# A change to a kernel

A Trainium2 kernel in Tile. Each change is traced through the code before it is run; then its result is given, and at the end why.

## The inputs

From the reference program:

~~~python
D_MODEL = 1024
BATCH = 1
SEQ = 512
DEPTH = 2
N_MIXERS = 2
N_GLA_LAYERS = (DEPTH + 1) // 2
N_ATTN_LAYERS = DEPTH // 2
GRID_W = 64
GLA_HEADS = 4
GLA_KEY_DIM = D_MODEL // 2
GLA_VAL_DIM = D_MODEL
GLA_DK = GLA_KEY_DIM // GLA_HEADS
GLA_DV = GLA_VAL_DIM // GLA_HEADS
GLA_GATE_RANK = 16
GLA_GATE_NORMALIZER = 16.0
GLA_CHUNK = 64
GLA_IN_DIM = 2 * GLA_KEY_DIM + 2 * GLA_VAL_DIM + 2 * GLA_GATE_RANK
ATTN_HEAD_DIM = 128
ATTN_Q_HEADS = D_MODEL // ATTN_HEAD_DIM
ATTN_KV_HEADS = 2
ATTN_GROUP = ATTN_Q_HEADS // ATTN_KV_HEADS
ATTN_QKV_DIM = (ATTN_Q_HEADS + 2 * ATTN_KV_HEADS) * ATTN_HEAD_DIM
QUERY_BLOCK = 128
ROPE_THETA = 10000.0
ROPE_PAIRS_PER_AXIS = ATTN_HEAD_DIM // 4
D_FF = 2816
CONV_WIDTH = 3
NORM_EPS = 1e-6
kernel_name = 'hybrid_gla_gqa2drope_convffn_encoder'
_drawn_inputs = setup_inputs
def setup_inputs(seed: int = 0) -> dict:
    key = jax.random.key(seed)
    ks = jax.random.split(key, 20)
    nrm = lambda k, shape, s: jax.random.normal(k, shape, jnp.float32) * s
    NG, NA = N_GLA_LAYERS, N_ATTN_LAYERS
    return {
        'x': nrm(ks[0], (BATCH, SEQ, D_MODEL), 1.0),
        'norm_mix': 1.0 + nrm(ks[1], (DEPTH, D_MODEL), 0.01),
        'norm_ffn': 1.0 + nrm(ks[2], (DEPTH, D_MODEL), 0.01),
        'gla_w_in': nrm(ks[3], (NG, D_MODEL, GLA_IN_DIM), D_MODEL ** -0.5),
        'gla_w_gate_up_f': nrm(ks[4], (NG, GLA_GATE_RANK, GLA_KEY_DIM), GLA_GATE_RANK ** -0.5),
        'gla_b_gate_f': nrm(ks[5], (NG, GLA_KEY_DIM), 0.1),
        'gla_w_gate_up_b': nrm(ks[6], (NG, GLA_GATE_RANK, GLA_KEY_DIM), GLA_GATE_RANK ** -0.5),
        'gla_b_gate_b': nrm(ks[7], (NG, GLA_KEY_DIM), 0.1),
        'gla_norm': 1.0 + nrm(ks[8], (NG, GLA_DV), 0.01),
        'gla_w_out': nrm(ks[9], (NG, GLA_VAL_DIM, D_MODEL), GLA_VAL_DIM ** -0.5),
        'attn_w_qkv': nrm(ks[10], (NA, D_MODEL, ATTN_QKV_DIM), D_MODEL ** -0.5),
        'attn_q_norm': 1.0 + nrm(ks[11], (NA, ATTN_HEAD_DIM), 0.01),
        'attn_k_norm': 1.0 + nrm(ks[12], (NA, ATTN_HEAD_DIM), 0.01),
        'attn_w_out': nrm(ks[13], (NA, ATTN_Q_HEADS * ATTN_HEAD_DIM, D_MODEL),
                          (ATTN_Q_HEADS * ATTN_HEAD_DIM) ** -0.5),
        'ffn_w_up': nrm(ks[14], (DEPTH, D_MODEL, 2 * D_FF), D_MODEL ** -0.5),
        'ffn_w_conv': nrm(ks[15], (DEPTH, CONV_WIDTH, 2 * D_FF), CONV_WIDTH ** -0.5),
        'ffn_b_conv': nrm(ks[16], (DEPTH, 2 * D_FF), 0.01),
        'ffn_w_down': nrm(ks[17], (DEPTH, D_FF, D_MODEL), D_FF ** -0.5),
    }
def setup_inputs(seed=0):
    import zlib
    import numpy as np
    out = dict(_drawn_inputs(seed))
    spreads = {}
    factors = {'norm_mix': 4.313,
     'norm_ffn': 5.795,
     'gla_b_gate_f': 2.853,
     'gla_b_gate_b': 2.903,
     'gla_norm': 8.0,
     'attn_q_norm': 38.552,
     'attn_k_norm': 45.035,
     'ffn_b_conv': 16.48}
    for name, (base, spread) in spreads.items():
        noise = np.random.default_rng([zlib.crc32(name.encode()), seed]).standard_normal(out[name].shape)
        drawn = base * np.exp(spread * noise) if base else spread * noise
        out[name] = __import__('jax').numpy.asarray(drawn.astype(out[name].dtype))
    for name, factor in factors.items():
        out[name] = (out[name] * factor).astype(out[name].dtype)
    return out
~~~

## The kernel

This version passes the check below. Parts that the changes do not touch are left out, as marked.

~~~python
import collections
from contextlib import ExitStack
import concourse.bass as bass
from concourse import mybir
from concourse._compat import with_exitstack
from concourse.masks import make_identity, make_lower_triangular
F32 = mybir.dt.float32
F32R = mybir.dt.float32r
U8 = mybir.dt.uint8
AF = mybir.ActivationFunctionType
ALU = mybir.AluOpType
P = 128
S = 512
D = 1024
KC = D // P
NT = S // P
EPS = 1e-6
GH, DK, DV = 4, 128, 256
CHUNK = 64
QH, HD = 8, 128
DFF = 2816
FC = DFF // P
SEG_BANKS = (("acc", "acc", "pt", "pt"), ("s", "s", "acc", "acc"), ("acc", "pt", "pt", "s"), ("s", "acc", "acc", "acc"))
GATE_STEPS, GATE_LAG = (1, 3, 5, 7, 10, 12, 15, 17), 2
LAGS = (5, 7)
Q_STEPS = {1: (0, (4,) * 4), 2: (4, (3, 3, 2, 2, 2, 2, 2)), 3: (11, (2,) * 8)}
Q_READY = {1: (4, (3, 3, 2, 1, 1, 0, 1)), 2: (11, (3, 2, 2, 1, 1, 1, 0, 1)), 3: (19, (3, 2, 2, 1, 1, 1, 0, 1))}
O_STEPS = (23, 25, 27, 29, 31, 32, 33, 34, 35, 36, 37, 38)
NQ, NPART = 4, 2
PLAIN = ([(c, k) for c in range(4) for k in range(16, 20)] + [(c, k) for c in range(4) for k in (20, 21)]
         + [(c, k) for c in range(4, 8) for k in range(16, 22)])
DOWN_AFTER = {9: 0, 17: 1}
PC_NORM = 0
PC_BG = PC_NORM + 32
PC_QK = PC_BG + 8
PC_N = PC_QK + 4
# ... lines 37 to 57 left out
):
    nc = tc.nc
    pe, act, dve, pool, sync = nc.tensor, nc.scalar, nc.vector, nc.gpsimd, nc.sync
    mm = pe.matmul
    cp = ctx.enter_context(tc.tile_pool(name="cp", bufs=1))
    sp = ctx.enter_context(tc.tile_pool(name="sp", bufs=1))
    pp = ctx.enter_context(tc.tile_pool(name="pp", bufs=1, space=bass.MemoryType.PSUM))
    uid = [0]
    def nm(s):
        uid[0] += 1
        return f"{s}{uid[0]}"
    PS = {"acc": 3, "s": 2, "pt": 2, "po": 1}
    def bank(tag, n):
        return pp.tile([P, S], F32, tag=tag, bufs=PS[tag], name=nm(n))
    def pair(tag, bufs, dt, n):
        return sp.tile([P, 2 * S], dt, tag=tag, bufs=bufs, name=nm(n))
    def big(dt, n):
        return pair("g", 22, dt, n)
    def tmp(tag, n, w=S):
        return sp.tile([P, w], F32, tag=tag, bufs={"u": 4, "t": 6, "sq": 3}[tag], name=nm(n))
    def tiny(w, n, tag="tiny"):
        return sp.tile([P, 8], F32, tag=tag, bufs={"tiny": 36, "tiny2": 4}[tag], name=nm(n))[:, :w]
    x = [cp.tile([P, S], F32, name=f"x{c}") for c in range(KC)]
    prm = cp.tile([P, PC_N], F32, name="prm")
    class Weights:
        def __init__(self):
            self.todo, self.made, self.raw, self.by_dma, self.pending = [], {}, {}, [], []
            self.sums, self.last, self.fine = {}, None, []
        def add(self, src, strips=None, pieces=2):
            for i in strips or range(src.shape[0]):
                self.todo += [(src, i, h) for h in range(pieces)]
                if pieces > 2:
                    self.sums[id(src), i] = {}
        def make(self, key):
            src, i, h = key
            if h == 0 and (id(src), i) not in self.raw:
                t = sp.tile([P, 4 * S], F32, tag="raw", bufs=2, name=nm("raw"))
# ... lines 95 to 111 left out
        def summed(self, raw, sums, h):
# ... lines 113 to 125 left out
            else:
# ... lines 127 to 129 left out
                hi, lo = (sp.tile([P, S], F32R, tag="sq", bufs=3, name=nm(n)) for n in ("wh4", "wl4"))
# ... lines 131 to 133 left out
            if h == 1:
                t = sp.tile([P, 4 * S], F32R, tag="ring", bufs=1, name=nm("ring"))
# ... lines 136 to 146 left out
        def flush(self):
            for lo, r in self.pending:
                pool.dma_start(lo.bitcast(F32), r, accum_op=ALU.add)
            self.pending = []
        def split(self, hi, lo, r, pieces, first):
            n = 2 * S // pieces
            for q in range(pieces):
                sl = slice(q * n, (q + 1) * n)
                if first and q == 0:
                    dve.tensor_copy(hi[:, sl], r[:, sl])
                else:
                    act.activation(hi[:, sl], r[:, sl], AF.Copy)
                dve.tensor_tensor(lo[:, sl], r[:, sl], hi[:, sl].bitcast(F32), ALU.subtract)
        def half(self, src, n, ahead=1):
            return self.piece(src, n // 2, n % 2, ahead)
        def piece(self, src, i, h, ahead):
            key = (id(src), i, h)
            self.flush()
            while key not in self.made:
                self.make(self.todo.pop(0))
            self.ahead(ahead - len(self.made) + 1)
            return self.made.pop(key)
        def ahead(self, n):
            while self.todo and n > 0:
                self.make(self.todo.pop(0))
                n -= 1
    W = Weights()
    up = [w_up[i] for i in range(2)]
    down_w = [w_down[i] for i in range(2)]
    def add_ffn(layer):
        first = 0
        for m, part in DOWN_AFTER.items():
            W.add(up[layer], range(first, m + 1))
            W.add(down_w[layer], range(part * NQ, (part + 1) * NQ), 4)
            at = len(W.todo) - 4 * NQ - 1
            W.todo[at : at + 2] = W.todo[at + 1], W.todo[at]
            first = m + 1
        W.add(up[layer], range(first, FC))
        W.add(down_w[layer], range(NPART * NQ, down_w[layer].shape[0]))
# ... lines 186 to 195 left out
    raw = [sp.tile([P, 4 * S], F32, tag="raw", bufs=2, name=f"first{i}") for i in range(2)]
# ... lines 197 to 203 left out
    identr = cp.tile([P, P], F32R, name="ident")
    dve.tensor_copy(identr, eye)
    ident = identr.bitcast(F32)
# ... lines 207 to 212 left out
    halfneg = cp.tile([P, 8], F32, name="halfneg")
    dve.tensor_copy(halfneg, warm[:, :8])
    ones = cp.tile([P, 1], F32, name="ones")
    dve.memset(ones, 1.0 / D)
    bd = cp.tile([P, 2], F32, name="bd")
    dve.memset(bd, 0.0)
    dve.memset(bd[0:64, 0:1], 1.0 / HD)
    dve.memset(bd[64:128, 1:2], 1.0 / HD)
    def rsqrt_eps(src, w, n, scale=None, tag="tiny"):
        t = tiny(w, n, tag)
        if scale is None:
            dve.tensor_scalar(t, src, EPS, None, ALU.add)
        else:
            dve.tensor_scalar(t, src, scale, EPS, ALU.mult, ALU.add)
        r = tiny(w, n, tag)
        pool.tensor_tensor(r, t, halfneg[:, :w], ALU.pow)
        return r
    def bcast_rows(cols):
        ps = bank("po", "bc")
        for j in range(NT):
            pe.transpose(ps[:, j * P : (j + 1) * P], cols[j], ident)
        return ps
    class Norm:
        def __init__(self, idx):
            self.idx = idx
            self.ss = None
            self.hl = [None] * KC
            self.done = 0
        def chunk(self, c, late=False):
            self.high(c)
            self.low(c)
            if not late:
                self.square(c)
        def weight(self, c):
            return prm[:, PC_NORM + self.idx * KC + c : PC_NORM + self.idx * KC + c + 1]
        def high(self, c):
            t = pair("xhl", 8, F32R, "xhl")
            act.activation(t[:, :S], x[c], AF.Copy, scale=self.weight(c))
            self.hl[c] = (t[:, :S], t[:, S:])
        def low(self, c):
            hi, lo = self.hl[c]
            dve.scalar_tensor_tensor(lo, x[c], self.weight(c), hi.bitcast(F32), ALU.mult, ALU.subtract)
        def square(self, c):
            q = tmp("sq", "sq")
            act.activation(q, x[c], AF.Square)
            if self.ss is None:
                self.ss = q
            else:
                dve.tensor_tensor(self.ss, self.ss, q, ALU.add)
            self.done += 1
        def tokens(self):
            assert self.done == KC
            ps = bank("po", "ms")
            for j in range(NT):
                mm(ps[:, j : j + 1], self.ss[:, j * P : (j + 1) * P], ones, start=True, stop=True)
            self.ms = ps[:, :NT]
            r = rsqrt_eps(self.ms, NT, "rtok")
            self.rtok = cp.tile([P, NT], F32, name=nm("rtok"))
            dve.tensor_copy(self.rtok, r)
        def rows(self):
            b = bcast_rows([self.rtok[:, j : j + 1].to_broadcast([P, P]) for j in range(NT)])
            self.R = sp.tile([P, S], F32, tag="R", bufs=1, name=nm("R"))
            dve.tensor_copy(self.R, b)
    def mm3(ps, wh, wl, mh, ml, start, stop):
        mm(ps, wh, mh, start=start, stop=False)
        mm(ps, wh, ml, start=False, stop=False)
        mm(ps, wl, mh, start=False, stop=stop)
    def feature_steps(wh, wl, hl, ps):
        for k in range(KC):
            sl = slice(k * P, (k + 1) * P)
            mm3(ps, wh[:, sl], wl[:, sl], *hl[k], k == 0, k == KC - 1)
            if k == 2:
                W.flush()
            yield
    def feature_tile(*a):
        for _ in feature_steps(*a):
            pass
    def token_steps(src, i0, hl, ps, width, per_half):
        for hf in range(KC // per_half):
            wh, wl = W.half(src, i0 + hf)
            late = src is w_vg and i0 > 0 and hf == 0
            for kk in range(per_half):
                todo = [(kk, j, i) for j in range(NT - late) for i in range(3)]
                if late and kk == 1:
                    todo += [(k, NT - 1, i) for k in range(2) for i in range(3)]
                if src is w_vg and i0 + hf * per_half + kk < 2:
                    todo.sort(key=lambda a: a[2])
                for a, j, i in todo:
                    k, sl = hf * per_half + a, slice(a * width, (a + 1) * width)
                    mm(ps[j][:, :width], hl[k][i == 2][:, j * P : (j + 1) * P], (wl if i == 1 else wh)[:, sl],
                       start=k == 0 and i == 0, stop=k == KC - 1 and i == 2)
                if kk == 1:
                    W.flush()
                yield
    def token_tiles(*a):
        for _ in token_steps(*a):
            pass
    def out_steps(src, hl, nxt):
        pss, ws = {}, {}
        def part(ng, ks):
            if ng not in pss:
                pss[ng] = [bank("s" if ng % 2 else "acc", "op") for _ in range(2)]
            for k in ks:
                hf, kk = divmod(k, 4)
                if (ng, hf) not in ws:
                    ws[ng, hf] = W.half(src, ng * 2 + hf)
                wh, wl = ws[ng, hf]
                for i, (wt, mv) in enumerate(((wh, hl[k][0]), (wh, hl[k][1]), (wl, hl[k][0]))):
                    for n in range(2):
                        sl = slice((kk * 2 + n) * P, (kk * 2 + n + 1) * P)
                        mm(pss[ng][n], wt[:, sl], mv, start=k == 0 and i == 0, stop=k == KC - 1 and i == 2)
                W.flush()
                yield
        def end(ng):
            for n in range(2):
                c = ng * 2 + n
                dve.tensor_tensor(x[c], x[c], pss[ng][n], ALU.add)
                nxt.chunk(c)
        yield from part(0, range(6))
        yield from part(1, range(6))
        for ng in range(2):
            yield from part(ng, (6, 7))
            end(ng)
        for ng in (2, 3):
            yield from part(ng, range(KC))
            end(ng)
    def gla(norm, nxt):
        norm.high(0)
        W.make(W.todo.pop(0))
        norm.low(0)
        for c in range(1, KC):
            norm.chunk(c, late=True)
        gc = big(F32, "gconst")
        mfull = gc[:, 0 : S + 1]
        gnw = gc[:, 640 : 640 + DV]
        v = [big(F32, "v") for _ in range(NT)]
        g = [big(F32, "g") for _ in range(NT)]
        def seg(i, between=None):
            ps = [bank(tag, "vg") for tag in SEG_BANKS[i]]
            for n, _ in enumerate(token_steps(w_vg, i * 4, norm.hl, ps, S, 2)):
                if between is not None:
                    between(n)
            return ps
        def seg_out(ps, dst, h):
            for j in range(NT):
                o = dst[j][:, h * S : (h + 1) * S]
                r = norm.rtok[:, j : j + 1]
                dve.tensor_scalar(o, ps[j], r, None, ALU.mult)
        ps = seg(0)
        for c in range(KC):
# ... lines 363 to 367 left out
        smask = cp.tile([P, P], U8, name="smask")
        tri = gc[:, 896 : 896 + P]
        make_lower_triangular(nc, tri, val=1.0, diag=False)
        dve.tensor_copy(smask, tri)
        cw = cp.tile([P, 2 * 2 * FC * 4], F32, name="cw")
        rraw = sp.tile([P, KC * 32], F32, tag="sq", bufs=3, name="rraw")
        sync.dma_start(rraw, w_r)
        rw = pair("wh", 3, F32R, "rw")
        rv = rraw.rearrange("p (k o c) -> p k o c", k=KC, o=1)
        rw4 = rw.rearrange("p (k o c) -> p k o c", k=KC, o=4)
        act.activation(rw4[:, :, 0:3, :], rv.to_broadcast([P, KC, 3, 32]), AF.Copy)
        dve.tensor_tensor(rw4[:, :, 3:4, :], rv, rw4[:, :, 0:1, :].bitcast(F32), ALU.subtract)
        graw = sp.tile([P, 4 * S], F32, tag="raw", bufs=2, name="graw")
        for i in range(4):
            sync.dma_start(graw[i * 32 : (i + 1) * 32, : 2 * S], w_gate)
        gst = big(F32R, "gst")
        act.activation(gst, graw[:, : 2 * S], AF.Copy)
        pool.tensor_tensor(gst[64:96, :], graw[64:96, : 2 * S], gst[64:96, :].bitcast(F32), ALU.subtract)
        rp = bank("acc", "rp")
        for k in range(KC):
            for i in range(2):
                mm(rp, rw[:, k * P : (k + 1) * P], norm.hl[k][i], start=k == 0 and i == 0, stop=k == KC - 1 and i == 1)
        norm.rows()
        rf = tmp("t", "rf")
        dve.tensor_tensor(rf, rp, norm.R, ALU.mult)
        rst = sp.tile([P, S], F32R, tag="t", bufs=6, name="rst")
        act.activation(rst, rf, AF.Copy)
        dve.tensor_tensor(rst[32:64, :], rf[32:64, :], rst[32:64, :].bitcast(F32), ALU.subtract)
        EK, FK = {}, {}
        act.preload_act_table_set("natural_log_exp_and_others")
        def gate(n):
            h, d = divmod(n, 2)
            z = bank("po", "z")
            col = (d * GH + h) * P
            mm(z, gst[:, col : col + P], rst, start=True, stop=True)
            b = prm[:, PC_BG + d * GH + h : PC_BG + d * GH + h + 1]
            a = tmp("u", "ga")
            act.activation(a, z, AF.Abs, bias=b)
            m = tmp("t", "gm")
            dve.tensor_scalar(m, z, b, 0.0, ALU.add, ALU.min)
            act.activation(a, a, AF.Exp, scale=-1.0)
            act.activation(a, a, AF.Ln, bias=1.0)
            dve.tensor_tensor(m, m, a, ALU.subtract)
            yield
            a3 = a.rearrange("p (s t) -> p s t", t=P)
            fk, t1 = tiny(4, "fk"), tiny(4, "t1")
            if d == 0:
                dve.tensor_tensor_scan(a, mfull[:, 0:S], m, 0.0, ALU.mult, ALU.add)
                first, second, halves = a[:, 63::P], a[:, 127::P], a3[:, :, :CHUNK]
                here, there = slice(0, 3), slice(1, 4)
            else:
                dve.tensor_tensor_scan(a[:, ::-1], mfull[:, 1 : S + 1][:, ::-1], m[:, ::-1], 0.0,
                                       ALU.mult, ALU.add)
                first, second, halves = a[:, 64::P], a[:, 0::P], a3[:, :, CHUNK:]
                here, there = slice(1, 4), slice(0, 3)
            dve.tensor_copy(t1, first)
            dve.tensor_tensor(fk[:, here], second[:, here], t1[:, there], ALU.add)
            dve.tensor_tensor(halves, halves, t1.rearrange("p (s o) -> p s o", o=1).to_broadcast([P, NT, CHUNK]),
                              ALU.subtract)
            e = big(F32, "ek")
            act.activation(e[:, :S], a, AF.Exp, scale=1.0 / 16)
            act.activation(e[:, S:], a, AF.Exp, scale=-1.0 / 16)
            act.activation(fk[:, here], fk[:, here], AF.Exp, scale=1.0 / 16)
            EK[h, d], FK[h, d] = e, fk
        gates = [gate(n) for n in range(2 * GH)]
        def beside(n):
            for lag in (GATE_LAG, 0):
                if n - lag in GATE_STEPS:
                    next(gates[GATE_STEPS.index(n - lag)], None)
        seg_out(seg(1, beside), v, 1)
        seg_out(seg(2, lambda n: beside(KC + n)), g, 0)
        seg_out(seg(3, lambda n: beside(2 * KC + n)), g, 1)
        oh = [None] * KC
        def proj(h):
            kqt = big(F32, "kq")
            tag = "acc" if h else "pt"
            psk = bank(tag, "k")
            feature_tile(*W.half(w_kq, 2 * h), norm.hl, psk)
            dve.tensor_tensor(kqt[:, S:], psk, norm.R, ALU.mult)
            psq = bank(tag, "q")
            feature_tile(*W.half(w_kq, 2 * h + 1), norm.hl, psq)
            dve.scalar_tensor_tensor(kqt[:, :S], psq, DK ** -0.5, norm.R, ALU.mult, ALU.mult)
            return kqt
        def core(h, kqt, then):
            ends = big(F32, "end")
            ends = [ends[:, :S], ends[:, S:]]
            for d in range(2):
                e, f = EK[h, d], ends[d]
                dve.tensor_tensor(e[:, S:], e[:, S:], kqt[:, S:], ALU.mult)
                dve.tensor_tensor(e[:, :S], e[:, :S], kqt[:, :S], ALU.mult)
                sup = slice(0, 3) if d == 0 else slice(1, 4)
                v3 = lambda t: t.rearrange("p (s t) -> p s t", t=P)[:, sup, :]
                pool.tensor_tensor(v3(f), v3(e[:, S:]), FK[h, d][:, sup].rearrange("p (s o) -> p s o", o=1)
                                   .to_broadcast([P, 3, P]), ALU.mult)
            orders, keys = ([0, 1, 2], [3, 2, 1]), []
            for d, order in enumerate(orders):
                kt = bank("pt", "kt")
                for i, s in enumerate(order):
                    pe.transpose(kt[:, i * P : (i + 1) * P], ends[d][:, s * P : (s + 1) * P], ident)
                kts = tmp("t", "kts")
                act.activation(kts[:, : 3 * P], kt[:, : 3 * P], AF.Copy)
                keys.append(kts)
            at = tmp("t", "at")
            banks = []
            for d in range(2):
                e = EK[h, d]
                b = bank("acc" if h == GH - 1 else "s", "in")
                for s in range(NT):
                    o = s * P
                    mm(b[:, o : o + P], e[:, S + o : S + o + P], e[:, o : o + P], start=True, stop=True)
                banks.append(b)
            act.activation(at, banks[0], AF.Copy)
            def upper():
                dve.copy_predicated(at3, msk, banks[1].rearrange("p (s c) -> p s c", c=P))
            at3 = at.rearrange("p (s c) -> p s c", c=P)
            msk = smask.rearrange("p (o c) -> p o c", o=1).to_broadcast([P, NT, P])
            st = {}
            hs = slice(h * DV, (h + 1) * DV)
            for d, order in enumerate(orders):
                kts = keys[d]
                sa = tmp("t", "sa")
                sb = tmp("t", "sb") if d == 0 else st["b"]
                st["b"] = sb
                step = 1 if d == 0 else -1
                kv = bank("acc", "kv")
                kv2 = bank("po", "kv2")
                place = [kv[:, :DV], kv[:, DV:], kv2[:, :DV]]
                slot = [sa[:, :DV], sa[:, DV:], sb[:, d * DV : (d + 1) * DV]]
                for i, s in enumerate(order):
                    mm(place[i], kts[:, i * P : (i + 1) * P], v[s][:, hs], start=True, stop=True)
                act.activation(slot[0], place[0], AF.Copy)
                for i in (1, 2):
                    last = dve.scalar_tensor_tensor(slot[i], slot[i - 1], FK[h, d][:, order[i] : order[i] + 1],
                                                    place[i], ALU.mult, ALU.add)
                for i, s in enumerate(order):
                    st[d, s + step] = slot[i]
                if d == 0:
                    with tc.issue_after(last.ins) if h == GH - 1 else ExitStack():
                        upper()
            if then is not None:
                then()
            oss = tiny(4, "oss")
            og = []
            for s in range(NT):
                if s % 2 == 0:
                    bo = bank("s", "o")
                po = bo[:, (s % 2) * DV : (s % 2 + 1) * DV]
                parts = [(at[:, s * P : (s + 1) * P], v[s][:, hs])]
                for d in range(2):
                    if (d, s) in st:
                        parts.append((EK[h, d][:, s * P : (s + 1) * P], st[d, s]))
                for i, (l, r) in enumerate(parts):
                    mm(po, l, r, start=i == 0, stop=i == len(parts) - 1)
                og.append(po)
            for s in range(NT):
                junk = tmp("sq", "junk", DV)
                act.activation(junk, og[s], AF.Square, accum_out=oss[:, s : s + 1])
            ors = rsqrt_eps(oss, NT, "ors", 1.0 / DV)
            for s in range(NT):
                dve.scalar_tensor_tensor(g[s][:, hs], og[s], ors[:, s : s + 1], g[s][:, hs], ALU.mult, ALU.mult)
        def tail(h):
            for c in (2 * h, 2 * h + 1):
                tp = bank("pt", "tp")
                for s in range(NT):
                    pe.transpose(tp[:, s * P : (s + 1) * P], g[s][:, c * P : (c + 1) * P], ident)
                t = pair("xhl", 8, F32R, "oT")
                act.activation(t[:, :S], tp, AF.Copy)
                dve.tensor_tensor(t[:, S:], tp, t[:, :S].bitcast(F32), ALU.subtract)
                oh[c] = (t[:, :S], t[:, S:])
        kqt = proj(0)
        for j in range(NT):
            act.activation(g[j], g[j], AF.Silu)
            pool.tensor_tensor(g[j].rearrange("p (h c) -> p h c", c=DV), g[j].rearrange("p (h c) -> p h c", c=DV),
                               gnw.rearrange("p (o c) -> p o c", o=1).to_broadcast([P, GH, DV]), ALU.mult)
        for h in range(GH):
            nxtk = proj(h + 1) if h + 1 < GH else None
            core(h, kqt, (lambda: tail(h - 1)) if h else None)
            kqt = nxtk
        sync.dma_start(cw, conv)
        osteps = out_steps(w_gout, oh, nxt)
        for _ in range(12):
            next(osteps)
        tail(GH - 1)
        for _ in osteps:
            pass
        return cw
    def ffn(layer, norm, cw, nxt):
        w_dn = down_w[layer]
        ahead = {(m + i // 2, i % 2): n for m in DOWN_AFTER for i, n in ((-1, 2), (0, 2), (1, 5))}
        plain = {}
        down = []
        quads = {}
        def act_up(m):
            res, pss = [], []
            for t in range(2):
                ps = bank("s" if t else "acc", "up")
                feature_tile(*W.half(up[layer], 2 * m + t, ahead.get((m, t), 1)), norm.hl, ps)
                pss.append(ps)
                if t == 0 and m in DOWN_AFTER:
                    down.append(down_part(DOWN_AFTER[m], m))
                    next(down[-1])
                if m == 0 and t == 0:
                    norm.tokens()
                elif m == 0:
                    norm.rows()
            for t in range(2):
                ps = pss[t]
                cc = ((layer * 2 + t) * FC + m) * 4
                w = lambda i: cw[:, cc + i : cc + i + 1]
                u = tmp("u", "u")
                dve.tensor_tensor(u, ps, norm.R, ALU.mult)
                y = tmp("t", "y")
                act.activation(y, u, AF.Identity, scale=w(1), bias=w(3))
                dve.scalar_tensor_tensor(y[:, 1:], u[:, : S - 1], w(0), y[:, 1:], ALU.mult, ALU.add)
                dve.scalar_tensor_tensor(y[:, : S - 1], u[:, 1:], w(2), y[:, : S - 1], ALU.mult, ALU.add)
                res.append(y)
            act.activation(res[1], res[1], AF.Silu)
            dve.tensor_tensor(res[0], res[0], res[1], ALU.mult)
            return res[0]
        H = S // 2
        def split(y, t, o=0, n=S):
            act.activation(t[:, o : o + n], y, AF.Copy)
            dve.tensor_tensor(t[:, S + o : S + o + n], y, t[:, o : o + n].bitcast(F32), ALU.subtract)
        def prepare(p, y1, y2):
            q = tmp("t", "q")
            b11, b12, b21, b22 = y1[:, :H], y1[:, H:], y2[:, :H], y2[:, H:]
            pool.tensor_tensor(q[:, :H], b22, b12, ALU.subtract)
            pool.tensor_tensor(b12, b11, b12, ALU.subtract)
            t = [big(F32R, "gu") for _ in range(3)]
            if p % 2 == 0:
                quads["half"] = big(F32R, "gu")
            t4 = quads["half"]
            split(y2, t[1])
            split(y1, t[0])
            dve.scalar_tensor_tensor(q[:, H:], b12, -1.0, b22, ALU.mult, ALU.subtract)
            split(q, t[2])
            dve.scalar_tensor_tensor(b21, q[:, H:], -1.0, b21, ALU.mult, ALU.subtract)
            o = (p % 2) * H
            split(b21, t4, o, H)
            half = lambda a, i: (a[:, i : i + H], a[:, S + i : S + i + H])
            quads[p] = {1: half(t[0], 0), 5: half(t[0], H), 2: half(t[1], 0), 3: half(t[1], H),
                        7: half(t[2], 0), 6: half(t[2], H), 4: half(t4, o)}
        PLACE = {1: (0, S), 7: (0, 0), 6: (1, S), 5: (1, 0), 2: (2, 0), 4: (2, S), 3: (3, 0)}
        def down_part(part, m):
            src = w_dn
            pairs = [quads.pop(part * NQ + i) for i in range(NQ)]
            st = [{} for _ in range(NQ)]
            pieces = {}
            def product(n, i, dst, start):
                h, o = PLACE[i]
                if (n, h) not in pieces:
                    pieces[n, h] = W.piece(src, part * NQ + n, h, 3)
                wh, wl = pieces[n, h]
                for j in range(NQ):
                    sl = slice(o + j * P, o + (j + 1) * P)
                    mh, ml = pairs[j][i]
                    for a, (w, m) in enumerate(((wh, mh), (wh, ml), (wl, mh))):
                        mm(dst, w[:, sl], m, start=start and j == 0 and a == 0, stop=j == NQ - 1 and a == 2,
                           skip_group_check=True)
                W.flush()
            def begin(n):
                r = st[n]
                r[1] = bank("acc", "r1")
                product(n, 1, r[1][:, :H], True)
                r[2] = bank("acc", "r2")
                act.activation(r[2][:, :H], r[1][:, :H], AF.Copy)
            begin(0)
            yield
            for n in range(NQ):
                r, c, d = st[n], x[2 * n], x[2 * n + 1]
                r1, r2 = r[1][:, :H], r[2][:, :H]
                product(n, 6, r2, False)
                r3 = bank("s", "r3")[:, :H]
                act.activation(r3, r2, AF.Copy)
                r4 = bank("pt", "r4")[:, :H]
                product(n, 7, r4, True)
                product(n, 2, r1, False)
                product(n, 5, r2, False)
                r5 = tmp("u", "r5", H)
                act.activation(r5, r2, AF.Copy)
                dve.tensor_tensor(c[:, :H], c[:, :H], r1, ALU.add)
                product(n, 4, r3, False)
                if n + 1 < NQ:
                    begin(n + 1)
                two = lambda a: a.rearrange("p (o t) -> p o t", t=H)
                dve.tensor_tensor(two(d), two(d), two(r4).to_broadcast([P, 2, H]), ALU.subtract)
                dve.tensor_tensor(d[:, H:], d[:, H:], r5, ALU.subtract)
                dve.tensor_tensor(d[:, :H], d[:, :H], r3, ALU.subtract)
                product(n, 3, r2, False)
                dve.tensor_tensor(c[:, H:], c[:, H:], r2, ALU.add)
                if n == 1 and m < 2 * NQ * NPART:
                    prepare(m // 2, *late)
        def end(c, ps):
            if nxt is not None or c < KC - 1:
                dve.tensor_tensor(x[c], x[c], ps, ALU.add)
                if nxt is not None:
                    nxt.chunk(c)
                else:
                    sync.dma_start(out[c * P : (c + 1) * P, :], x[c])
            else:
                for sl, queue in ((slice(0, S // 2), sync), (slice(S // 2, S), act)):
                    dve.tensor_tensor(x[c][:, sl], x[c][:, sl], ps[:, sl], ALU.add)
                    queue.dma_start(out[c * P : (c + 1) * P, sl], x[c][:, sl])
        last = late = None
        for m in range(FC):
            y = act_up(m)
            if m >= 2 * NQ * NPART:
                t = big(F32R, "gu")
                split(y, t)
                plain[m] = (t[:, :S], t[:, S:])
            elif m % 2 == 0:
                last = y
            elif m not in DOWN_AFTER:
                prepare(m // 2, last, y)
            if m in DOWN_AFTER:
                late = last, y
                for _ in down[-1]:
                    pass
        cur, open_ = None, {}
        for u, (c, k) in enumerate(PLAIN):
            if u % 8 == 0:
                cur = W.half(w_dn, NPART * NQ * 2 + u // 8)
            sl = slice((u % 8) * P, (u % 8 + 1) * P)
            if c not in open_:
                open_[c] = bank("s" if c == 3 else "acc", "dn")
            mm3(open_[c], cur[0][:, sl], cur[1][:, sl], *plain[k], k == 2 * NQ * NPART, k == FC - 1)
            if k == FC - 1:
                end(c, open_[c])
    def attention(norm, nxt):
        act.preload_act_table_set("natural_log_exp_and_others")
        cs = big(F32, "rope")
        sync.dma_start(cs, rope)
        cos, sin = cs[:, :S], cs[:, S:]
        eps = cp.tile([P, 2 * NT], F32, name="eps")
        eps = {1.0: eps[:, :NT], float(HD): eps[:, NT:]}
        by_block = lambda a: a.rearrange("p (j o) -> p j o", o=1).to_broadcast([P, NT, 2])
        by_two = lambda a: a.rearrange("p (j e) -> p j e", e=2)
        def scale_tok(sq, by, keep):
            ps = bank("pt", "hs")
            for j in range(NT):
                mm(ps[:, 2 * j : 2 * j + 2], sq[:, j * P : (j + 1) * P], bd, start=True, stop=True)
            t = tiny(8, "hs", "tiny2")
            dve.scalar_tensor_tensor(by_two(t), by_two(ps[:, :8]), by, by_block(eps[by]), ALU.mult, ALU.add)
            o = cp.tile([P, 8], F32, name=nm(keep))
            pool.tensor_tensor(o, t, halfneg, ALU.pow)
            return o
        def roped(i, wcol, by, keep, tag="acc"):
            pa, pb = bank(tag, "A"), bank(tag, "B")
            yield from feature_steps(*W.half(qk_order[i], 0), norm.hl, pa)
            yield from feature_steps(*W.half(qk_order[i], 1), norm.hl, pb)
            qa, qb = tmp("sq", "qa"), tmp("sq", "qb")
            act.activation(qa, pa, AF.Square)
            act.activation(qb, pb, AF.Square)
            dve.tensor_tensor(qa, qa, qb, ALU.add)
            yield
            wa, wb = prm[:, wcol : wcol + 1], prm[:, wcol + 1 : wcol + 2]
            t = [tmp("u", "rt") for _ in range(4)]
            rt = ((t[0], pa, wa, cos), (t[2], pa, wa, sin), (t[1], pb, wb, sin), (t[3], pb, wb, cos))
            def turned(n):
                dst, src, w, tab = rt[n]
                dve.scalar_tensor_tensor(dst, src, w, tab, ALU.mult, ALU.mult)
            turned(0)
            yield
# ... lines 731 to 738 left out
            yield
            res = big(F32, "ry")
            res = [res[:, :S], res[:, S:]]
            sub = dve if tag == "s" or keep == "ksc" else pool
            def head(e):
                r = slice(64 * e, 64 * e + 64)
                sub.tensor_tensor(res[e][0:64, :], t[0][r, :], t[1][r, :], ALU.subtract)
                pool.tensor_tensor(res[e][64:128, :], t[2][r, :], t[3][r, :], ALU.add)
                return res[e]
            return head, sc
        def split(y, tile_):
            act.activation(tile_[:, :S], y, AF.Copy)
            dve.tensor_tensor(tile_[:, S:], y, tile_[:, :S].bitcast(F32), ALU.subtract)
        def whole(gen):
            while True:
                try:
                    next(gen)
                except StopIteration as e:
                    return e.value
# ... lines 758 to 770 left out
        heads = {}
        def qpair(i, tag="acc"):
            head, sc = yield from roped(1 + i, PC_QK, float(HD), "qsc", tag)
            for e in range(2):
                y = head(e)
                yield
                t = big(F32R, "q")
                split(y, t)
                heads[2 * i + e] = (t, sc, e)
                yield
        def run(gen, n):
            for _ in range(n):
                next(gen)
# ... lines 784 to 809 left out
        oh = [None] * QH
# ... lines 811 to 824 left out
        def shares(h, j):
            p, sm, rc = probs[h, j]
            dve.reciprocal(rc, sm)
            dve.tensor_scalar(p, p, rc, None, ALU.mult)
            probs[h, j] = p
        ring = sp.tile([P, 4 * S], F32R, tag="ring", bufs=1, name=nm("ring"))
        def copy(h, j):
            n = (h * NT + j) % 5
            if n < 4:
                t = ring[:, n * S : (n + 1) * S]
            else:
                t = sp.tile([P, S], F32R, tag="t", bufs=6, name=nm("pr"))
            act.dma_start(t.bitcast(F32), probs[h, j])
            probs[h, j] = t
# ... lines 839 to 896 left out
def _layout(inputs):
# ... lines 898 to 918 left out
    col = np.tile(np.arange(64, dtype=np.float32), 8)
# ... lines 920 to 932 left out
    def outw(m):
        return con(ks(m).reshape(KC, P, 4, 2, P).transpose(2, 1, 0, 3, 4).reshape(4, P, 4 * S))
    a["w_gout"] = outw(i["gla_w_out"][0])
    w = i["attn_w_qkv"][0]
    def halves(m):
        n = m.shape[1] // 256
        t = m.reshape(KC, P, n, 2, 2, 64)
        return t.transpose(2, 1, 4, 0, 3, 5).reshape(n, P, 4 * S)
# ... lines 941 to 946 left out
    order = []
# ... lines 948 to 956 left out
def kernel(**inputs):
# ... lines 958 to 964 left out
    for name, a in _layout(inputs).items():
        arrays[f"in_{name}_dram"] = a
        args[name] = nc.dram_tensor(f"in_{name}_dram", a.shape, _mybir.dt.from_np(a.dtype), kind="ExternalInput").ap()
    args["out"] = nc.dram_tensor("out_0_dram", (D, S), _mybir.dt.from_np(_np.dtype("float32")), kind="ExternalOutput").ap()
# ... lines 969 to 973 left out
~~~

## The check

Each version is built for the chip and then run in the instruction-level simulator with its race detector on. The run must end, and the outputs must be finite and agree with the reference within bounds. A version can fail by a data race, a semaphore race, a deadlock, NaN or inf, wrong values, a read of memory that it has not written, or a refusal by the build. The simulator fills memory that was never written with NaN and refuses most reads of bytes that still belong to an earlier tile. Tile gives a tile its slot at its first write; tiles of one tag take their slots in the order in which the code first writes them, while other ready work may be reordered; a deadlock over slots is found when the kernel is built.

## Change 1, to the kernel above

~~~diff
--- before.py
+++ after.py
@@ -438,53 +438,75 @@
         seg_out(seg(2, lambda n: beside(KC + n)), g, 0)
         seg_out(seg(3, lambda n: beside(2 * KC + n)), g, 1)
         oh = [None] * KC
-        def proj(h):
+        def kproj(h):
             kqt = big(F32, "kq")
-            tag = "acc" if h else "pt"
-            psk = bank(tag, "k")
+            psk = bank("acc" if h else "pt", "k")
             feature_tile(*W.half(w_kq, 2 * h), norm.hl, psk)
             dve.tensor_tensor(kqt[:, S:], psk, norm.R, ALU.mult)
-            psq = bank(tag, "q")
+            return kqt
+        def qproj(h, kqt):
+            psq = bank("acc" if h else "pt", "q")
             feature_tile(*W.half(w_kq, 2 * h + 1), norm.hl, psq)
             dve.scalar_tensor_tensor(kqt[:, :S], psq, DK ** -0.5, norm.R, ALU.mult, ALU.mult)
-            return kqt
-        def core(h, kqt, then):
-            ends = big(F32, "end")
-            ends = [ends[:, :S], ends[:, S:]]
+        ORDERS = ([0, 1, 2], [3, 2, 1])
+        def f32r(tag, n):
+            return sp.tile([P, S], F32R, tag=tag, bufs={"u": 4, "t": 6}[tag], name=nm(n))
+        def keys(h, kqt):
+            ends, copies = big(F32, "end"), big(F32R, "endr")
             for d in range(2):
-                e, f = EK[h, d], ends[d]
+                e = EK[h, d]
+                f, r = ends[:, d * S : (d + 1) * S], copies[:, d * S : (d + 1) * S]
                 dve.tensor_tensor(e[:, S:], e[:, S:], kqt[:, S:], ALU.mult)
-                dve.tensor_tensor(e[:, :S], e[:, :S], kqt[:, :S], ALU.mult)
                 sup = slice(0, 3) if d == 0 else slice(1, 4)
                 v3 = lambda t: t.rearrange("p (s t) -> p s t", t=P)[:, sup, :]
-                pool.tensor_tensor(v3(f), v3(e[:, S:]), FK[h, d][:, sup].rearrange("p (s o) -> p s o", o=1)
-                                   .to_broadcast([P, 3, P]), ALU.mult)
-            orders, keys = ([0, 1, 2], [3, 2, 1]), []
-            for d, order in enumerate(orders):
-                kt = bank("pt", "kt")
-                for i, s in enumerate(order):
-                    pe.transpose(kt[:, i * P : (i + 1) * P], ends[d][:, s * P : (s + 1) * P], ident)
-                kts = tmp("t", "kts")
-                act.activation(kts[:, : 3 * P], kt[:, : 3 * P], AF.Copy)
-                keys.append(kts)
-            at = tmp("t", "at")
+                dve.tensor_tensor(v3(f), v3(e[:, S:]), FK[h, d][:, sup].rearrange("p (s o) -> p s o", o=1)
+                                  .to_broadcast([P, 3, P]), ALU.mult)
+                cols = slice(sup.start * P, sup.stop * P)
+                act.dma_start(r[:, cols].bitcast(F32), f[:, cols])
+            return copies
+        def inner(h, kqt, copies):
             banks = []
             for d in range(2):
                 e = EK[h, d]
+                dve.tensor_tensor(e[:, :S], e[:, :S], kqt[:, :S], ALU.mult)
                 b = bank("acc" if h == GH - 1 else "s", "in")
                 for s in range(NT):
                     o = s * P
                     mm(b[:, o : o + P], e[:, S + o : S + o + P], e[:, o : o + P], start=True, stop=True)
                 banks.append(b)
+            rows = []
+            for d, order in enumerate(ORDERS):
+                kt = bank("pt", "kt")
+                for i, s in enumerate(order):
+                    pe.transpose(kt[:, i * P : (i + 1) * P].bitcast(F32R),
+                                 copies[:, d * S + s * P : d * S + (s + 1) * P], identr)
+                hi, lo = f32r("t", "kth")[:, : 3 * P], f32r("u", "ktl")[:, : 3 * P]
+                act.activation(hi, kt[:, : 3 * P], AF.Copy)
+                dve.tensor_tensor(lo, kt[:, : 3 * P], hi.bitcast(F32), ALU.subtract)
+                rows.append((hi, lo))
+            at = tmp("t", "at")
             act.activation(at, banks[0], AF.Copy)
-            def upper():
-                dve.copy_predicated(at3, msk, banks[1].rearrange("p (s c) -> p s c", c=P))
             at3 = at.rearrange("p (s c) -> p s c", c=P)
             msk = smask.rearrange("p (o c) -> p o c", o=1).to_broadcast([P, NT, P])
+            dve.copy_predicated(at3, msk, banks[1].rearrange("p (s c) -> p s c", c=P))
+            hi, lo = f32r("u", "ath"), f32r("u", "atl")
+            act.activation(hi, at, AF.Copy)
+            dve.tensor_tensor(lo, at, hi.bitcast(F32), ALU.subtract)
+            return rows, (hi, lo)
+        def values(h):
+            t = sp.tile([P, 4 * S], F32R, tag="ring", bufs=1, name=nm("vr"))
+            for s in range(NT):
+                r = v[s][:, h * DV : (h + 1) * DV]
+                hi = t[:, s * DV : (s + 1) * DV]
+                act.activation(hi, r, AF.Copy)
+                dve.tensor_tensor(t[:, 2 * S + s * DV : 2 * S + (s + 1) * DV], r, hi.bitcast(F32), ALU.subtract)
+            return [(t[:, s * DV : (s + 1) * DV], t[:, 2 * S + s * DV : 2 * S + (s + 1) * DV]) for s in range(NT)]
+        gr = {}
+        def outer(h, rows, at, vs):
             st = {}
             hs = slice(h * DV, (h + 1) * DV)
-            for d, order in enumerate(orders):
-                kts = keys[d]
+            for d, order in enumerate(ORDERS):
+                kh, kl = rows[d]
                 sa = tmp("t", "sa")
                 sb = tmp("t", "sb") if d == 0 else st["b"]
                 st["b"] = sb
@@ -494,55 +516,64 @@
                 place = [kv[:, :DV], kv[:, DV:], kv2[:, :DV]]
                 slot = [sa[:, :DV], sa[:, DV:], sb[:, d * DV : (d + 1) * DV]]
                 for i, s in enumerate(order):
-                    mm(place[i], kts[:, i * P : (i + 1) * P], v[s][:, hs], start=True, stop=True)
+                    sl = slice(i * P, (i + 1) * P)
+                    mm3(place[i], kh[:, sl], kl[:, sl], *vs[s], True, True)
                 act.activation(slot[0], place[0], AF.Copy)
                 for i in (1, 2):
-                    last = dve.scalar_tensor_tensor(slot[i], slot[i - 1], FK[h, d][:, order[i] : order[i] + 1],
-                                                    place[i], ALU.mult, ALU.add)
+                    dve.scalar_tensor_tensor(slot[i], slot[i - 1], FK[h, d][:, order[i] : order[i] + 1],
+                                             place[i], ALU.mult, ALU.add)
                 for i, s in enumerate(order):
                     st[d, s + step] = slot[i]
-                if d == 0:
-                    with tc.issue_after(last.ins) if h == GH - 1 else ExitStack():
-                        upper()
-            if then is not None:
-                then()
-            oss = tiny(4, "oss")
             og = []
             for s in range(NT):
                 if s % 2 == 0:
                     bo = bank("s", "o")
-                po = bo[:, (s % 2) * DV : (s % 2 + 1) * DV]
-                parts = [(at[:, s * P : (s + 1) * P], v[s][:, hs])]
-                for d in range(2):
-                    if (d, s) in st:
-                        parts.append((EK[h, d][:, s * P : (s + 1) * P], st[d, s]))
+                og.append(bo[:, (s % 2) * DV : (s % 2 + 1) * DV])
+                sl = slice(s * P, (s + 1) * P)
+                for i, (l, r) in enumerate(((at[0], vs[s][0]), (at[0], vs[s][1]), (at[1], vs[s][0]))):
+                    mm(og[s], l[:, sl], r, start=s % 2 == 0 and i == 0, stop=False, skip_group_check=True)
+            oss = tiny(4, "oss")
+            for s in range(NT):
+                parts = [(EK[h, d][:, s * P : (s + 1) * P], st[d, s]) for d in range(2) if (d, s) in st]
                 for i, (l, r) in enumerate(parts):
-                    mm(po, l, r, start=i == 0, stop=i == len(parts) - 1)
-                og.append(po)
+                    mm(og[s], l, r, start=False, stop=i == len(parts) - 1, skip_group_check=True)
             for s in range(NT):
                 junk = tmp("sq", "junk", DV)
                 act.activation(junk, og[s], AF.Square, accum_out=oss[:, s : s + 1])
             ors = rsqrt_eps(oss, NT, "ors", 1.0 / DV)
+            gr[h] = big(F32R, "gr")
             for s in range(NT):
                 dve.scalar_tensor_tensor(g[s][:, hs], og[s], ors[:, s : s + 1], g[s][:, hs], ALU.mult, ALU.mult)
+                act.dma_start(gr[h][:, s * DV : (s + 1) * DV].bitcast(F32), g[s][:, hs])
         def tail(h):
-            for c in (2 * h, 2 * h + 1):
+            t3 = gr.pop(h)
+            for c in range(2):
                 tp = bank("pt", "tp")
                 for s in range(NT):
-                    pe.transpose(tp[:, s * P : (s + 1) * P], g[s][:, c * P : (c + 1) * P], ident)
+                    pe.transpose(tp[:, s * P : (s + 1) * P].bitcast(F32R),
+                                 t3[:, s * DV + c * P : s * DV + (c + 1) * P], identr)
                 t = pair("xhl", 8, F32R, "oT")
                 act.activation(t[:, :S], tp, AF.Copy)
                 dve.tensor_tensor(t[:, S:], tp, t[:, :S].bitcast(F32), ALU.subtract)
-                oh[c] = (t[:, :S], t[:, S:])
-        kqt = proj(0)
+                oh[2 * h + c] = (t[:, :S], t[:, S:])
+        kqt = kproj(0)
+        copies = keys(0, kqt)
         for j in range(NT):
             act.activation(g[j], g[j], AF.Silu)
             pool.tensor_tensor(g[j].rearrange("p (h c) -> p h c", c=DV), g[j].rearrange("p (h c) -> p h c", c=DV),
                                gnw.rearrange("p (o c) -> p o c", o=1).to_broadcast([P, GH, DV]), ALU.mult)
+        qproj(0, kqt)
         for h in range(GH):
-            nxtk = proj(h + 1) if h + 1 < GH else None
-            core(h, kqt, (lambda: tail(h - 1)) if h else None)
-            kqt = nxtk
+            rows, at = inner(h, kqt, copies)
+            if h + 1 < GH:
+                kqt = kproj(h + 1)
+                copies = keys(h + 1, kqt)
+            vs = values(h)
+            if h:
+                tail(h - 1)
+            outer(h, rows, at, vs)
+            if h + 1 < GH:
+                qproj(h + 1, kqt)
         sync.dma_start(cw, conv)
         osteps = out_steps(w_gout, oh, nxt)
         for _ in range(12):
~~~

### Trace

1. The hunks in order.
- `proj` becomes `kproj` and `qproj`: tile `kq` (tag g), one bank each, `pt` for h = 0 and `acc` otherwise.
- `core` becomes `keys`, `inner`, `values`, `outer`. `keys`: g tiles `end` and `endr`, a DVE product in place of a pool one, and an ACT DMA of bytes into `endr`.
- `inner`: banks `in` (`s`, or `acc` for h = 3), two `kt` banks (`pt`) through F32R transposes, splits in tags t and u, `at` split in tag u.
- `values`: one `ring` tile holding hi and lo of v.
- `outer`: `kv` (`acc`), `kv2` (`po`), three-product matmuls, `o` banks (`s`) with one start per bank, g tile `gr` filled by ACT DMA.
- `tail`: `tp` (`pt`) by F32R transposes from `gr`, output `oT` in tag `xhl`.
- The driver: per h, `inner(h)`, `kproj(h+1)`, `keys(h+1)`, `values(h)`, `tail(h-1)`, `outer(h)`, `qproj(h+1)`. `upper` and its `issue_after` go.

2. Bytes of `endr`. For d = 0 `sup` is 0..3, so columns 0..383 are written; `inner` reads blocks 0, 1, 2, columns 0..383. For d = 1 `sup` is 1..4, so columns 512+128..512+511; blocks 3, 2, 1 read exactly those. `end` is written over the same columns before its DMA. No unwritten byte is read.

3. Bytes of `gr` and `ring`. `gr[h]` takes four 256-column pieces, 0..1023; `tail` reads `s*256 + c*128`, the last at 768+128..1023. `ring` has 2048 columns: hi at 0..1023, lo at 1024..2047, and the list returned uses the same offsets. Both close on the arithmetic.

4. Do the F32R transposes keep all bits and pass the operand rules? The tiles are filled with `.bitcast(F32)` DMAs, as the printed `copy` of attention does, and output and input types agree. The Trainium skill says that on trn2 a transpose writes the input dtype uncast. It does not say how a 4-byte round-type operand passes through. Nothing printed refutes it.

5. Written bits in the `o` banks. For s = 0 the first matmul has `start` true, which clears the bits of the whole 2 KiB bank over its quadrants. For s = 1 `start=s % 2 == 0 and i == 0` is false; columns 256..511 have clear bits, so the first product overwrites and the next two add. The state products then run with `start=False` and add. s = 2 and s = 3 repeat this in the second bank. The Trainium skill on PSUM allows exactly this: the first flag only on the first matmul of the bank, later groups on disjoint columns. The values are right.

6. Tags t and u. First writes of t per h: `kth`, `kth`, `at`, `sa`, `sb`, `sa`, six tiles for six slots. Those of u: `ktl`, `ktl`, `ath`, `atl`, four for four. The next h first writes them in `inner(h+1)`, after every reader in `outer(h)`. No wait points forward here.

7. Tag g, 22 slots. Long-lived at h = 0: v 4, g 4, EK 8, `gconst` 1, making 17; `kq`, `end`, `endr` make 20. Around `keys(1)` three more are asked for, but `kq0`, `end0` and `endr0` are freed by work written earlier (`inner(0)` and the DMAs), and `gconst` by the gate scaling. `ring` has one slot: `values(h+1)` waits for `outer(h)`, which is earlier. The summed weights and the attention ring are first written later.

8. Tag `xhl`, 8 slots. `Norm.high` does `t = pair("xhl", 8, F32R, "xhl")` for each of c = 0..7, so `norm.hl` fills all eight. Their readers include `feature_tile(*W.half(w_kq, 2 * h + 1), norm.hl, psq)` in `qproj(h)`, up to h = 3. So no `xhl` slot frees before `qproj(3)` has read its chunk. `tail(0)` takes `t = pair("xhl", 8, F32R, "oT")` at h = 1. Question: what stands between that write and `qproj(3)`?

9. The order before the change: h = 1 ran `proj(2)`, `core(1)` with `tail(0)`; h = 2 began with `proj(3)`. The two `tp` banks held both `pt` slots until `oT` could be written, but between `tail(0)` and `proj(3)` nothing asked for `pt`, since `proj(3)` uses `acc`. So `proj(3)` finished, `xhl` freed, and only then did `kt` of `core(2)` need `pt`.

10. The order after the change, `pt` first writes: `k0`, `q0`, `kt(0)` twice, `kt(1)` twice, `tp(0)` c = 0 and c = 1, then `kt(2)` twice in `inner(2)`. `tp(0)` is released only when `act.activation(t[:, :S], tp, AF.Copy)` and the subtraction into `t[:, S:]` have run, and both write an `oT` tile that has no slot until `qproj(3)`. With two `pt` slots both held, `kt(2)` cannot be written.

11. Could `qproj(3)` be moved ahead of `inner(2)` as ready work? Its `psq` is an `acc` tile. The `acc` first writes from there are: `kv` twice in `outer(1)`, `q2`, `k3`, `kv` twice in `outer(2)`, then `q3`. Tiles of one tag are first written in code order, so `q3` follows `kv(2)`. `kv(2)` is written by `mm3(place[i], kh[:, sl], kl[:, sl], *vs[s], True, True)`, where `kh` and `kl` are split from `kt(2)`. So `q3` needs `kv(2)`, which needs `kt(2)`, which needs a `pt` slot from `tp(0)`, which needs an `xhl` slot, which needs `q3`'s matmuls. The circle closes.

12. Is there an escape through an earlier release of one chunk? `feature_steps` reads `*hl[k]` for every k from 0 to 7 in each call, so each of the eight tiles has a reader in `qproj(3)`. `k3` alone frees none. The lines left out after `seg(0)` (363 to 367) come before the gates and could not remove those printed readers. The circle stands.

13. Remaining places. The weights keep their order k0, q0, k1, q1 and so on. `values` reads v and runs on ACT and DVE only. At h = 3 `inner` takes two `acc` banks, freed by the copy and the predicated copy before `kv`. The moved product from pool to DVE reads SBUF only. None adds an earlier fault.

14. Weighing. The slot circle of steps 8 to 12 is certain under the stated order of first writes and is met when the kernel is built. A refusal of an F32R transpose operand would come sooner, but nothing printed supports one. The forecast is that the build finds a deadlock over slots, around `tail(0)`, `inner(2)` and `qproj(3)`.

Verdict before the run: it deadlocks (chance of passing: 6 in 100).

### Result

The version deadlocked.

~~~text
DeadlockException: Deadlock detected!
Tile oT212_1249 (needed by I-1250, InstActivation from kernel.py::556) is waiting for a slot of tag 'xhl' of pool 'sp' (bufs=8); all of that tag's slots are held by xhl10_137, xhl11_140, xhl12_143, xhl13_146, xhl4_119, xhl7_128, xhl8_131, xhl9_134.
Tile vr290_1604 (needed by I-1605, InstActivation from kernel.py::501) is waiting for a slot of tag 'ring' of pool 'sp' (bufs=1); all of that tag's slots are held by vr253_1439.
Tile kt238_1377 (needed by I-1378, InstMatmult from kernel.py::481) is waiting for a slot of tag 'pt' of pool 'pp' (bufs=2); all of that tag's slots are held by tp211_1244, tp213_1252.
Tile wh317_1735 (needed by I-1737, InstActivation from kernel.py::158) is waiting for a slot of tag 'wh' of pool 'sp' (bufs=3); all of that tag's slots are held by wh249_1402, wh277_1540, wh314_1705.
Tile raw342_1896 (needed by I-1897, InstDMACopy from kernel.py::98) is waiting for a slot of tag 'raw' of pool 'sp' (bufs=2); all of that tag's slots are held by raw316_1733, raw323_1781.
If the tiles on a line above must be live at the same time, raise bufs= for their tag or give some of them another tag.
  line 1000, in kernel: with _tile.TileContext(nc) as tc:
~~~

## Trying a fix

Steps 8 to 11 found this. `oT212_1249` lacks one of 8 `xhl` slots, `kt238_1377` one of the 2 `pt` slots held by `tp211_1244` and `tp213_1252`; `ring`, `wh` and `raw` wait downstream. Tails 0 and 1 must follow `qproj(3)`, while `gr` keeps their data.

~~~diff
--- before.py
+++ after.py
@@ -570,6 +570,7 @@
                 copies = keys(h + 1, kqt)
             vs = values(h)
-            if h:
-                tail(h - 1)
+            if h == GH - 1:
+                for i in range(h):
+                    tail(i)
             outer(h, rows, at, vs)
             if h + 1 < GH:
~~~

At h = 3 all readers of `norm.hl` and both `kt(3)` tiles are written before any `tp`, so six `oT` tiles find freed `xhl` slots and the first 12 output steps find chunks 0 to 5. Tag g holds up to three waiting `gr` tiles, but `EK` pairs free meanwhile; the count stays near 20 of 22. The remaining risk is what the deadlock hid: the F32R transposes, the shared `o` bank groups, and values. Chance of passing: 80 in 100.

The patched version passed the check.

The run confirms that the circle over slots is gone and that the F32R transposes and shared `o` banks pass; it was not run on a chip. The patch cures the fault for the check and gives up only the early transposes of `tail(0)` and `tail(1)`. "Tails 0 and 1 must follow `qproj(3)`" is too strict as a rule for the order of the code: while `oT` stays in `xhl`, its writes wait for `qproj(3)`, but `tail(0)` need only be written after the `kt` tiles of `inner(2)`. `tail(1)` already stood there, because `kproj(3)`, `outer(2)` and `qproj(3)` ask for no `pt` bank. That smaller move is untested here.

## Why change 1 failed

The rule is Tile's, stated with the check: a slot is given at first write, in code order within a tag.

The `xhl` request stood in `tail` before the change. There `proj(3)` came after `tail(0)` and before `core(2)`, so nothing asked for `pt` in between. Splitting `qproj` off to follow `outer` removed that protection.

On a chip. The build stops while the instructions are being ordered, so no program exists and nothing reaches a chip.

The trace in hindsight. Steps 8 to 11 decided it and hold. The message confirms the `xhl` and `pt` holders; the `acc` link comes from the code, as the message has no `acc` line. The patched version settles that the F32R transposes of step 4 and the shared `o` banks of step 5 are accepted by this check. Step 7 on the `ring` order and step 12 on the lines after `seg(0)` rested partly on left-out code. No second fault showed.

To carry over. When a reader is moved after work that used to follow it, list every tile that it is the last to read, and check whether anything earlier in the new order waits for a slot of such a tile's tag while it keeps a slot of any tag that the intervening work needs.
